# A change to a kernel

A Trainium2 kernel in Tile for eight cores. Each change is traced through the code before it is run; then its result is given, and at the end why.

## The inputs

From the reference program:

~~~python
D_MODEL = 1024
BATCH = 1
SEQ = 128
DEPTH = 2
DEC_BATCH = 1
DEC_SEQ = 512
PAST_LEN = 128
GRID_W = 64
N_HEADS = 16
N_KV_HEADS = 4
HEAD_DIM = D_MODEL // N_HEADS
AXIS_DIM = HEAD_DIM // 2
ROPE_THETA = 10000.0
Q_BLOCK = 128
N_ATTN_LAYERS = (DEPTH + 1) // 2
N_CONV_LAYERS = DEPTH // 2
CONV_W = 3
PEER_HEADS = 8
N_KEYS = 128
N_EXPERTS = N_KEYS * N_KEYS
D_KEY = 256
D_KEY_HALF = D_KEY // 2
PEER_TOPK = 16
TOK_BLOCK = 128
N_MOD = 6
EPS = 1e-6
kernel_name = "hybrid_dit_gqa_shortconv_peer_step"
_drawn_inputs = setup_float32
def setup_float32(seed: int = 0) -> dict:
    key = jax.random.key(0)
    ks = jax.random.split(key, 24)
    f32 = jnp.float32
    D = D_MODEL
    nrm = lambda k, shape, s: jax.random.normal(k, shape, f32) * s
    qkv_cols = (N_HEADS + 2 * N_KV_HEADS) * HEAD_DIM
    return {
        "x_prompt": nrm(ks[0], (BATCH, SEQ, D), 1.0),
        "x_sample": nrm(ks[1], (DEC_BATCH, DEC_SEQ, D), 1.0),
        "cache_k": nrm(ks[2], (DEC_BATCH, N_ATTN_LAYERS, PAST_LEN, N_KV_HEADS, HEAD_DIM), 1.0),
        "cache_v": nrm(ks[3], (DEC_BATCH, N_ATTN_LAYERS, PAST_LEN, N_KV_HEADS, HEAD_DIM), 1.0),
        "c": nrm(ks[4], (DEC_BATCH, D), 1.0),
        "c_ctx": nrm(ks[5], (D,), 1.0),
        "w_ada": nrm(ks[6], (DEPTH, D, N_MOD * D), 0.5 * D ** -0.5),
        "b_ada": nrm(ks[7], (DEPTH, N_MOD * D), 0.02),
        "norm_mix": 1.0 + nrm(ks[8], (DEPTH, D), 0.02),
        "norm_ffn": 1.0 + nrm(ks[9], (DEPTH, D), 0.02),
        "norm_final": 1.0 + nrm(ks[10], (D,), 0.02),
        "w_qkv": nrm(ks[11], (N_ATTN_LAYERS, D, qkv_cols), D ** -0.5),
        "q_gain": 1.0 + nrm(ks[12], (N_ATTN_LAYERS, HEAD_DIM), 0.02),
        "k_gain": 1.0 + nrm(ks[13], (N_ATTN_LAYERS, HEAD_DIM), 0.02),
        "w_o": nrm(ks[14], (N_ATTN_LAYERS, N_HEADS * HEAD_DIM, D), (N_HEADS * HEAD_DIM) ** -0.5),
        "w_bcx": nrm(ks[15], (N_CONV_LAYERS, D, 3 * D), D ** -0.5),
        "conv_w": nrm(ks[16], (N_CONV_LAYERS, CONV_W, D), CONV_W ** -0.5),
        "conv_b": nrm(ks[17], (N_CONV_LAYERS, D), 0.02),
        "w_conv_out": nrm(ks[18], (N_CONV_LAYERS, D, D), D ** -0.5),
        "w_pq": nrm(ks[19], (DEPTH, D, PEER_HEADS * D_KEY), D ** -0.5),
        "sub_keys": nrm(ks[20], (DEPTH, PEER_HEADS, 2, N_KEYS, D_KEY_HALF), D_KEY_HALF ** -0.5),
        "u_exp": nrm(ks[21], (DEPTH, N_EXPERTS, D), D ** -0.5),
        "v_exp": nrm(ks[22], (DEPTH, N_EXPERTS, D), PEER_HEADS ** -0.5),
    }
def setup_float32(seed=0):
    import zlib
    import numpy as np
    out = dict(_drawn_inputs(seed))
    spreads = {}
    factors = {'cache_k': 5.233,
     'cache_v': 4.45,
     'norm_mix': 2.99,
     'norm_ffn': 4.348,
     'norm_final': 8.329,
     'q_gain': 8.0,
     'k_gain': 2.833,
     'conv_b': 27.588}
    for name, (base, spread) in spreads.items():
        noise = np.random.default_rng([zlib.crc32(name.encode()), seed]).standard_normal(out[name].shape)
        drawn = base * np.exp(spread * noise) if base else spread * noise
        out[name] = __import__('jax').numpy.asarray(drawn.astype(out[name].dtype))
    for name, factor in factors.items():
        out[name] = (out[name] * factor).astype(out[name].dtype)
    return out
def setup_inputs():
    return {k: jnp.asarray(v).astype(jnp.bfloat16) for k, v in setup_float32(0).items()}
~~~

## The kernel

This version passes the check below. Parts that the changes do not touch are left out, as marked.

~~~python
from contextlib import ExitStack
import numpy as np
import ml_dtypes
import concourse.bass as bass
import concourse.tile as tile
from concourse import mybir
from concourse.kernels.custom_comms.mesh import (
    tile_mesh_allgather_device,
    tile_mesh_alltoall_device,
    tile_mesh_reducescatter_device,
)
F32 = mybir.dt.float32
BF = mybir.dt.bfloat16
I32 = mybir.dt.int32
U16 = mybir.dt.uint16
ACTF = mybir.ActivationFunctionType
OP = mybir.AluOpType
AX = mybir.AxisListType
GROUPS = [list(range(8))]
CORES = ("core_a", "core_b", "hbm")
EPS = 1e-6
TL, TS, TP = 80, 64, 16
BLOCKS = [(0, 1, 16), (1, 1, 8), (2, 1, 5), (3, 1, 4), (4, 1, 3), (5, 3, 2), (8, 8, 1)]
NC_ = 50
def input_shard_spec():
    return {
        "x_prompt": (None, CORES, None),
        "x_sample": (None, CORES, None),
        "w_ada": (None, None, CORES),
        "b_ada": (None, CORES),
        "u_exp": (None, CORES, None),
        "v_exp": (None, CORES, None),
    }
def const_tables():
    bf = ml_dtypes.bfloat16
    eye = np.eye(128, dtype=np.float32)
# ... lines 37 to 47 left out
    iota = np.tile(np.arange(128, dtype=np.float32), (128, 1))
# ... lines 49 to 65 left out
class K:
    pass
def kernel(tc, ins, outs):
    with ExitStack() as es:
        body(es, tc, ins, outs)
def body(es, tc, ins, outs):
    nc = tc.nc
    mm = nc.tensor.matmul
# ... lines 74 to 78 left out
    wp = es.enter_context(tc.sbuf_pool(name="wp", bufs=8))
# ... lines 80 to 82 left out
    def big(shape, dt=F32):
        return psb.tile(shape, dt, tag="big", name="big")
    def small(shape, dt=F32, tag=None):
        if tag is not None:
            return pss.tile(shape, dt, tag=tag, name="sm")
        flip[0] ^= 1
        return pss.tile(shape, dt, tag="sm" if flip[0] or fix[0] else "su", name="sm")
    def pu_tile(shape, dt):
        return pss.tile(shape, dt, tag="su", name="su")
    flip, fix = [0], [0]
    nc.scalar.preload_act_table(ACTF.Silu)
    rows = const.tile([96, 128], BF, name="rows")
    rows_c = const.tile([16, 128], BF, name="rows_c")
    nc.sync.dma_start(out=rows_c[0:8, :], in_=ins["c"][:, :].rearrange("a (r p) -> (a r) p", p=128))
    nc.sync.dma_start(out=rows_c[8:16, :], in_=ins["c_ctx"][:].rearrange("(r p) -> r p", p=128))
    cb = const.tile([128, 6, 128], BF, name="cb")
    nc.sync.dma_start(out=cb[:], in_=cb_d[:, :].rearrange("p (a b) -> p a b", a=6))
    eye, onesm, blkm, rotm, iota, iota1 = (cb[:, i, :] for i in range(6))
    wada = {}
    def load_wada(l, after=None):
        wada[l] = []
        for kk in range(2):
            t = wp.tile([128, 4, 768], BF, tag="w", name="wada")
            if after is not None:
                hold(t[0:1, 0, 0:1], after)
            nc.sync.dma_start(
                out=t[:], in_=ins["w_ada"][l, kk * 512:kk * 512 + 512, :].rearrange("(k p) n -> p k n", p=128)
            )
            wada[l].append(t)
    xin = const.tile([80, 1024], BF, tag="skT", name="xin")
    nc.sync.dma_start(out=xin[0:64, :], in_=ins["x_sample"][0, :, :])
    nc.sync.dma_start(out=xin[64:80, :], in_=ins["x_prompt"][0, :, :])
    brow = const.tile([1, 2, 768], BF, name="brow")
# ... lines 116 to 118 left out
    def load_sk(l, after=None):
        t = const.tile([128, 16, 128], BF, tag="skn", name="skn")
        if after is not None:
            hold(t[0:1, 0, 0:1], after)
        nc.sync.dma_start(out=t[:], in_=ins["sub_keys"][l, :, :, :, :].rearrange("h c n d -> n (h c) d"))
        skn[l] = t
    def make_skT(l):
        t = const.tile([128, 16, 128], BF, tag="skT", name="skT")
        for b in range(4):
            ps = small([128, 4, 128], BF)
            for j in range(4):
                nc.tensor.transpose(ps[:, j, :], skn[l][:, b * 4 + j, :], eye)
            nc.any.tensor_copy(t[:, b * 4:b * 4 + 4, :], ps[:])
        skT[l] = t
    def hold(t, after):
        nc.gpsimd.tensor_copy(t, after)
    def load_w(src, after=None):
        t = wp.tile([128, 8, 512], BF, tag="w", name="w")
        if after is not None:
            hold(t[0:1, 0, 0:1], after)
        nc.sync.dma_start(out=t[:], in_=src.rearrange("(k p) n -> p k n", p=128))
        return t
    eyef = const.tile([128, 128], F32, name="eyef")
    nc.vector.tensor_copy(eyef[:], eye)
    nc.vector.memset(rows[:], 0.0)
    ones2 = const.tile([1, 4], BF, name="ones2")
    nc.vector.memset(ones2[:, 0:2], 1.0)
    nc.vector.memset(ones2[:, 2:4], 0.0)
    mski = const.tile([80, 2], I32, name="mski")
# ... lines 148 to 150 left out
    tab = const.tile([128, 128], F32, name="tab")
    cosb = lambda n: tab[:, 0:64].unsqueeze(1).to_broadcast([128, n, 64])
    sinb = lambda n: tab[:, 64:128].unsqueeze(1).to_broadcast([128, n, 64])
    cols = const.tile([128, 96], F32, name="cols")
    rps = small([128, 96], BF)
    nc.tensor.transpose(rps[:, 0:16], rows_c[:], eye[0:16, 0:16])
    scf = const.tile([128, 8, 2], F32, name="scf")
    nc.scalar.activation(scf[:], rps[:, 0:16].rearrange("p (c k) -> p k c", c=2), ACTF.Silu)
    tc.keep_in_program_order(nc.scalar.preload_act_table_set("natural_log_exp_and_others"))
    sc = const.tile([128, 8, 4], BF, name="sc")
# ... lines 161 to 164 left out
    def mods_send(l):
        ps = small([128, 6, 4])
        for m in range(6):
            mm(ps[:, m, :], lhsT=brow[0:1, l, m * 128:(m + 1) * 128], rhs=ones2[0:1, :], start=True, stop=False)
            for k in range(8):
                mm(ps[:, m, :], lhsT=wada[l][k // 4][:, k % 4, m * 128:(m + 1) * 128], rhs=sc[:, k, :], start=False, stop=k == 7)
        mlo = act2.tile([128, 6, 2], F32, name="mlo")
        nc.vector.tensor_copy(mlo[:], ps[:, :, 2:4])
        mcol = act2.tile([128, 6, 2], F32, name="mcol")
        nc.vector.tensor_tensor(mcol[:], ps[:, :, 0:2], mlo[:], OP.add)
        pt = small([12, 128])
        nc.tensor.transpose(pt[:], mcol[:].rearrange("p a b -> p (a b)"), eyef[:])
        mrow = act2.tile([12, 128], F32, name="mrow")
        nc.vector.tensor_copy(mrow[:], pt[:])
        mall = act2.tile([12, 8, 128], F32, name="mall", bufs=1)
        tile_mesh_allgather_device(tc, mall[:], mrow[:], "R p f -> S p R f", replica_groups=GROUPS)
        mods[l] = mall[:]
    def mods_take(l):
        mall = mods[l]
        arrived["mods"] = mall[0:1, 0, 0:1]
        pm = small([128, 8, 12])
        for r in range(8):
            nc.tensor.transpose(pm[:, r, :], mall[:, r, :], eyef[0:12, 0:12])
        md = const.tile([128, 6, 8, 2], F32, tag="md%d" % l, name="md")
        nc.vector.tensor_copy(md[:].rearrange("p a b c -> p (a b c)"), pm[:].rearrange("p a b -> p (a b)"))
        mods[l] = md
    x = const.tile([128, 8, 80], F32, name="x")
# ... lines 192 to 195 left out
    epst = const.tile([128, 1], F32, name="epst")
    nc.vector.memset(epst[:], EPS)
    def rsqrt(out, ms):
        nc.scalar.activation(out, ms, ACTF.Ln, bias=epst[:, 0:1])
        nc.scalar.activation(out, out, ACTF.Exp, scale=-0.5)
    HALVES = (slice(0, 4), slice(4, 8))
    def stats(c0=0, c1=80):
        n = c1 - c0
        sq = act2.tile([128, 8, n], BF, tag="sq", name="sq", bufs=1)
        for s in HALVES:
            nc.scalar.activation(sq[:, s, :], x[:, s, c0:c1], ACTF.Square)
        ps = small([128, n])
        for k in range(8):
            mm(ps[:], lhsT=onesm, rhs=sq[:, k, :], start=k == 0, stop=k == 7)
        rstd = act2.tile([128, n], F32, tag="rstd", name="rstd")
        rsqrt(rstd[:], ps[:])
        return rstd
    def norm(A, B, split=False, c0=0, c1=80, rstd=None):
        n = c1 - c0
        xn = act2.tile([128, 8, n], F32, tag="xn", name="xn", bufs=1)
        h = act2.tile([128, 8, n], BF, tag="h", name="h")
        for s in HALVES:
            xs = x[:, s, c0:c1]
            if B is None:
                nc.vector.tensor_tensor(xn[:, s, :], xs, A[:, s].unsqueeze(2).to_broadcast([128, 4, n]), OP.mult)
            else:
                modop(xn[:, s, :], xs, A[:, s, :], OP.mult, c0, c1)
        if rstd is None:
            rstd = stats(c0, c1)
        hl = act2.tile([128, 8, 80], BF, name="hl", bufs=1) if split else None
        for s in HALVES:
            rb = rstd[:].unsqueeze(1).to_broadcast([128, 4, n])
            if B is None:
                nc.vector.tensor_tensor(h[:, s, :], xn[:, s, :], rb, OP.mult)
                continue
            nc.vector.tensor_tensor(xn[:, s, :], xn[:, s, :], rb, OP.mult)
            if split:
                modop(xn[:, s, :], xn[:, s, :], B[:, s, :], OP.add, c0, c1)
                nc.scalar.copy(h[:, s, :], xn[:, s, :])
                nc.vector.tensor_tensor(hl[:, s, :], xn[:, s, :], h[:, s, :], OP.subtract)
            else:
                modop(h[:, s, :], xn[:, s, :], B[:, s, :], OP.add, c0, c1)
        return (h, hl) if split else h
    def segs(c0, c1):
        return [(a, b, c) for a, b, c in ((c0, min(c1, 64), 0), (max(c0, 64), c1, 1)) if a < b]
    def modop(out, in0, m, op, c0=0, c1=80):
        for a, b, c in segs(c0, c1):
            n = m.shape[1]
            i0 = in0[:, :, a - c0:b - c0]
            nc.vector.tensor_tensor(out[:, :, a - c0:b - c0], i0, m[:, :, c:c + 1].to_broadcast([128, n, b - a]), op)
# ... lines 246 to 251 left out
    for half in range(2):
        nc.scalar.dma_start(out=rows[88:89, half * 64:half * 64 + 64], in_=ins["q_gain"][:, :])
        nc.scalar.dma_start(out=rows[89:90, half * 64:half * 64 + 64], in_=ins["k_gain"][:, :])
    nc.sync.dma_start(out=tab[:], in_=tab_d[bass.ds(pid_s, 1), :, :].rearrange("a p t -> (a p) t"))
    mods_send(0)
    mods_take(0)
    wkv, *wqs = [load_w(ins["w_qkv"][0, :, i * 512:(i + 1) * 512], arrived["mods"]) for i in (2, 0, 1)]
    load_sk(0, arrived["mods"])
    ck = const.tile([128, 256], BF, name="ck")
    cv = const.tile([128, 256], BF, name="cv")
    nc.sync.dma_start(out=ck[:], in_=ins["cache_k"][0, 0, :, :, :].rearrange("t g d -> t (g d)"))
    nc.sync.dma_start(out=cv[:], in_=ins["cache_v"][0, 0, :, :, :].rearrange("t g d -> t (g d)"))
    ci = const.tile([80, 128 + NC_], I32, name="ci")
# ... lines 265 to 276 left out
    def make_ab(l, mix):
        md = mods[l]
        o = 0 if mix else 3
        nw = (nmix if mix else nffn)[l]
        a = const.tile([128, 8, 2], F32, tag="a%d%d" % (l, mix), name="a_s")
        nc.vector.scalar_tensor_tensor(
            out=a[:], in0=md[:, o + 1, :, :], scalar=1.0, in1=nw.unsqueeze(2).to_broadcast([128, 8, 2]), op0=OP.add, op1=OP.mult
        )
        return a[:], md[:, o, :, :], md[:, o + 2, :, :]
    def proj(w, lcols, rhs, ps, rhs2=None):
        for j, get in enumerate(lcols):
            for k in range(8):
                last = mm(ps[:, j, :], lhsT=get(w, k), rhs=rhs[:, k, :], start=k == 0, stop=k == 7 and rhs2 is None)
                if rhs2 is not None:
                    mm(ps[:, j, :], lhsT=get(w, k), rhs=rhs2[:, k, :], start=False, stop=k == 7)
        return last
    std4 = [lambda w, k, j=j: w[:, k, j * 128:(j + 1) * 128] for j in range(4)]
    def residual(p, G, k0, n, c0=0, c1=80):
        tmp = act2.tile([128, n, c1 - c0], F32, tag="rtmp", name="rtmp")
        modop(tmp, p, G[:, k0:k0 + n, :], OP.mult, c0, c1)
        xv = x[:, k0:k0 + n, c0:c1]
        nc.vector.tensor_tensor(xv, xv, tmp[:], OP.add)
    Am, Bm, Gm = make_ab(0, True)
    h, hl = norm(Am, Bm, split=True, rstd=rstd0)
    with ExitStack() as a_es:
        ap = a_es.enter_context(tc.sbuf_pool(name="attn", bufs=1))
        ap2 = a_es.enter_context(tc.sbuf_pool(name="attn2", bufs=3))
        pk = small([128, 2, 80])
# ... lines 305 to 307 left out
        def headnorm(src, gain, dst):
            n = dst.shape[1]
            sq = ap2.tile([128, n, 80], BF, tag="hsq%d" % n, name="hsq")
            nc.scalar.activation(sq[:], src, ACTF.Square)
            ps = small([128, n, 80])
            mm(ps[:], lhsT=blkm, rhs=sq[:], start=True, stop=True)
            r = ap2.tile([128, n, 80], F32, tag="hr%d" % n, name="hr")
            rsqrt(r[:], ps[:])
            nc.vector.scalar_tensor_tensor(out=dst, in0=src, scalar=gain, in1=r[:], op0=OP.mult, op1=OP.mult)
        def split(src, hi, lo):
            nc.scalar.copy(hi, src)
            nc.vector.tensor_tensor(lo, src, hi, OP.subtract)
        def rope(qn, n):
            nh = ap2.tile([128, n, 64], BF, tag="nh%d" % n, name="nh")
            nl = ap2.tile([128, n, 64], BF, tag="nl%d" % n, name="nl")
            split(qn[:, :, 0:64], nh[:], nl[:])
            ps = small([128, n, 64])
            mm(ps[:], lhsT=rotm, rhs=nh[:], start=True, stop=False)
            mm(ps[:], lhsT=rotm, rhs=nl[:], start=False, stop=True)
            t1 = ap2.tile([128, n, 64], F32, tag="t1%d" % n, name="t1")
            t2 = ap2.tile([128, n, 64], F32, tag="t2%d" % n, name="t2")
            nc.vector.tensor_tensor(t2[:], qn[:, :, 0:64], cosb(n), OP.mult)
            nc.vector.tensor_tensor(t1[:], ps[:], sinb(n), OP.mult)
            nc.vector.tensor_tensor(qn[:, :, 0:64], t1[:], t2[:], OP.add)
        kv = ap.tile([128, 6, 80], BF, name="kv")
        nc.scalar.copy(kv[:, 4:6, :], pvv[:])
        kn = ap2.tile([128, 2, 80], F32, name="kn")
# ... lines 335 to 337 left out
        KV = ap.tile([128, 8, 6, 80], BF, name="KV")
        tile_mesh_allgather_device(tc, KV[:], kv[:], "R p a t -> S p R a t", replica_groups=GROUPS)
        got = KV[0:1, 0, 0, 0:1]
        keep = arrived["kv1"] = const.tile([1, 1], BF, name="keep")[:]
        nc.gpsimd.tensor_copy(keep, got)
        wo = []
        for b in range(2):
            t = wp.tile([128, 8, 512], BF, tag="w", name="wo")
# ... lines 346 to 353 left out
        qS = ap.tile([128, 2, 8, 64], BF, name="qS")
        qP = ap.tile([128, 2, 8, 16], BF, name="qP")
        for p in range(2):
            pq = small([128, 4, 80])
            wqp = ap.tile([128, 8, 512], BF, name="wqp", bufs=2)
# ... lines 359 to 364 left out
            qn = ap2.tile([128, 4, 80], F32, name="qn")
            headnorm(pq[:], qg, qn[:])
            rope(qn[:], 4)
            ts = slice(p * 4, p * 4 + 4)
            split(qn[:, :, 0:64], qS[:, 0, ts, :], qS[:, 1, ts, :])
            split(qn[:, :, 64:80], qP[:, 0, ts, :], qP[:, 1, ts, :])
        ckT = ap.tile([128, 2, 128], BF, name="ckT")
        pc = small([128, 2, 128], BF)
        for i in range(2):
            nc.tensor.transpose(pc[:, i, :], ck[:, i * 128:i * 128 + 128], eye)
        nc.vector.tensor_copy(ckT[:], pc[:])
        make_skT(0)
        kP = ap.tile([128, 6, 8, 16], BF, name="kP")
        nc.vector.tensor_copy(kP[:], KV[:, :, :, 64:80].rearrange("p r a t -> p a r t"))
        vS = ap.tile([128, 2, 8, 64], BF, name="vS")
        nc.scalar.copy(vS[:], KV[:, :, 4:6, 0:64].rearrange("p r a t -> p a r t"))
        V = ap.tile([128, 4, 2, 128], BF, name="V")
        Vp = ap.tile([128, 2, 128], BF, name="Vp")
        kf = ap.tile([128, 2, 128], BF, name="kf")
        oT = ap.tile([128, 8, 80], BF, name="oT")
        flat = lambda v: v.rearrange("p a b -> p (a b)")
        def values():
            for kt in range(4):
                pv = small([128, 2, 128], BF)
                for i in range(2):
                    nc.tensor.transpose(pv[:, i, :], flat(vS[:, i, 2 * kt:2 * kt + 2, :]), eye)
                nc.scalar.copy(V[:, kt, :, :], pv[:])
            pv = small([128, 2, 128], BF)
            for i in range(2):
                nc.tensor.transpose(pv[:, i, :], flat(kP[:, 4 + i, :, :]), eye)
            nc.scalar.copy(Vp[:], pv[:])
            pv = small([128, 2, 128])
            for m in range(2):
                for c in range(2):
                    mm(pv[:, m, :], lhsT=flat(kP[:, 2 * c + m, :, :]), rhs=eye, start=c == 0, stop=c == 1)
            nc.vector.tensor_copy(kf[:], pv[:])
            nc.sync.dma_start(out=outs[3][0, 0, :, :, :].rearrange("t g d -> t (g d)"), in_=flat(Vp[:]))
            nc.sync.dma_start(out=outs[2][0, 0, :, :, :].rearrange("t g d -> t (g d)"), in_=flat(kf[:]))
        def softmax_a(S, P):
            mx = ap2.tile([P.shape[0], 3], F32, tag="mx%d" % P.shape[0], name="mx")
            nc.vector.reduce_max(mx[:, 0:1], S, AX.X, negate=True)
            nc.scalar.activation(P, S, ACTF.Exp, bias=mx[:, 0:1], accum_out=mx[:, 1:2])
            return mx
        def softmax_b(mx, P):
            nc.vector.reciprocal(mx[:, 2:3], mx[:, 1:2])
            nc.vector.tensor_scalar(P, P, mx[:, 2:3], None, OP.mult)
        class Sample:
            def __init__(self, m, rp, a):
                self.m, self.rp, self.a = m, rp, a
            def scores(self):
                m, sl, t0 = self.m, slice(self.a * 64, self.a * 64 + 64), self.m * 4 + self.rp * 2
                self.S = S = big([128, 640])
                lq = [flat(qS[sl, c, t0:t0 + 2, :]) for c in range(2)]
                mm(S[:, 0:512], lhsT=lq[0], rhs=KV[sl, :, m, 0:64], start=True, stop=False)
                mm(S[:, 0:512], lhsT=lq[0], rhs=KV[sl, :, 2 + m, 0:64], start=False, stop=False)
                mm(S[:, 0:512], lhsT=lq[1], rhs=KV[sl, :, m, 0:64], start=False, stop=True)
                mm(S[:, 512:640], lhsT=lq[0], rhs=ckT[sl, m, :], start=True, stop=False)
                mm(S[:, 512:640], lhsT=lq[1], rhs=ckT[sl, m, :], start=False, stop=True)
            def soft_a(self):
                self.P = ap2.tile([128, 640], BF, name="P")
                self.mx = softmax_a(self.S[:], self.P[:])
            def turn(self):
                softmax_b(self.mx, self.P[:])
                self.pT = small([128, 5, 128], BF, "sm")
                for kt in range(5):
                    nc.tensor.transpose(self.pT[:, kt, :], self.P[:, kt * 128:(kt + 1) * 128], eye)
            def turned(self):
                self.PT = ap2.tile([128, 5, 128], BF, name="PT")
                nc.scalar.copy(self.PT[:], self.pT[:])
            def values(self, pos):
                m, sl, t0 = self.m, slice(self.a * 64, self.a * 64 + 64), self.m * 4 + self.rp * 2
                if self.a == 0:
                    pos["s"] = small([128, 128], F32, "su")
                po = pos["s"]
                mm(po[sl, :], lhsT=V[:, 0, m, sl], rhs=self.PT[:, 0, :], start=True, stop=True)
                for kt in range(5):
                    lv = V[:, kt, m, sl] if kt < 4 else cv[:, m * 128 + self.a * 64:m * 128 + self.a * 64 + 64]
                    mm(po[sl, :], lhsT=lv, rhs=self.PT[:, kt, :], start=kt == 0, stop=kt == 4)
                if self.a == 1:
                    nc.vector.tensor_copy(oT[:, t0:t0 + 2, 0:64], po[:].rearrange("q (a b) -> q a b", a=2))
        class Prompt:
            def __init__(self, m, a):
                self.m, self.a, self.sl = m, a, slice(a * 64, a * 64 + 64)
            def scores(self):
                m, sl = self.m, self.sl
                self.S = small([64, 128], F32, "su")
                for i, (cq, ckk) in enumerate(((0, 0), (0, 2), (1, 0))):
                    mm(
                        self.S[:], lhsT=flat(qP[sl, cq, m * 4:m * 4 + 4, :]), rhs=flat(kP[sl, ckk + m, :, :]),
                        start=i == 0, stop=i == 2,
                    )
            def soft_a(self):
                self.P = ap2.tile([64, 128], BF, name="Pp")
                self.mx = softmax_a(self.S[:], self.P[:])
            def turn(self):
                softmax_b(self.mx, self.P[:])
                self.pT = small([128, 64], BF, "sm")
                nc.tensor.transpose(self.pT[:], self.P[:], eye[0:64, 0:64])
            def turned(self):
                self.PT = ap2.tile([128, 64], BF, name="PTp")
                nc.scalar.copy(self.PT[:], self.pT[:])
            def values(self, pos):
                po = small([128, 64], F32, "su")
                mm(po[self.sl, :], lhsT=Vp[:, self.m, self.sl], rhs=self.PT[:], start=True, stop=True)
                nc.vector.tensor_copy(
                    oT[self.sl, self.m * 4:self.m * 4 + 4, 64:80], po[self.sl, :].rearrange("q (a b) -> q a b", a=4)
                )
        items = []
        for m in range(2):
            for rp in range(2):
                items += [Sample(m, rp, 0), Sample(m, rp, 1), Prompt(m, rp)]
        ET = mybir.EngineType
        with tc.manual_schedule(engines={ET.PE, ET.DVE, ET.Activation}):
            items[0].scores()
            items[1].scores()
            items[0].soft_a()
            values()
            items[2].scores()
            pos = {}
            for i, it in enumerate(items):
                if i + 1 < len(items):
                    items[i + 1].soft_a()
                if i + 3 < len(items):
                    items[i + 3].scores()
                it.turn()
                it.turned()
                if i > 0:
                    items[i - 1].values(pos)
            items[-1].values(pos)
# ... lines 494 to 497 left out
    def peer(l, Af, Bf, Gf, got, after_v=None):
        wpq = [load_w(ins["w_pq"][l, :, i * 512:(i + 1) * 512], got) for i in range(4)]
        Vt = []
        un = []
        for i in range(16):
            t = wp.tile([128, 1024], BF, tag="un", name="un", bufs=4)
            if i < 3:
                hold(t[0:1, 0:1], got)
            nc.sync.dma_start(out=t[:], in_=ins["u_exp"][l, i * 128:(i + 1) * 128, :])
            un.append(t)
        fix[0] = 1
        h = norm(Af, Bf)
        H = work.tile([128, 8, 8, 80], BF, tag="H", name="H")
        tile_mesh_allgather_device(tc, H[:], h[:], "R p k t -> S p R k t", replica_groups=GROUPS)
        ga = work.tile([128, 16, 2, 8, 40], BF, tag="ga", name="ga")
        Grs = []
        with tc.sbuf_pool(name="route%d" % l, bufs=1) as rp, tc.sbuf_pool(name="route2%d" % l, bufs=2) as rp2:
            qT = rp.tile([128, 16, 80], BF, name="qT")
# ... lines 516 to 519 left out
            sE = work.tile([80, 16, 128], F32, tag="Gs1", name="sE")
# ... lines 521 to 531 left out
            v = rp.tile([80, 16, 16], F32, name="v")
            for m in range(16):
                tmp = rp2.tile([80, 128], F32, name="mrt")
# ... lines 535 to 537 left out
            idx = rp.tile([80, 8, 2, 16], I32, name="idx")
# ... lines 539 to 541 left out
            idf = rp.tile([80, 8, 2, 16], F32, name="idf")
# ... lines 543 to 545 left out
            cand = rp.tile([80, 8, NC_], F32, name="cand")
            ce = rp.tile([80, 8, NC_], F32, name="ce")
# ... lines 548 to 567 left out
            w16 = rp.tile([80, 8, 16], F32, name="w16")
            for hh in range(8):
                tmp = rp2.tile([80, NC_], F32, name="mrt2")
# ... lines 571 to 574 left out
            pe = rp.tile(sh3, F32, name="pe")
            nc.vector.tensor_tensor(pe[:], cand[:], w16[:, :, 0:1].to_broadcast(sh3), OP.subtract)
            nc.scalar.activation(pe[:], pe[:], ACTF.Exp)
            msk = rp.tile(sh3, F32, name="msk")
            nc.vector.tensor_tensor(msk[:], cand[:], w16[:, :, 15:16].to_broadcast(sh3), OP.is_ge)
            nc.vector.tensor_tensor(pe[:], pe[:], msk[:], OP.mult)
            Z = rp.tile([80, 8, 2], F32, name="Z")
            nc.vector.tensor_reduce(Z[:, :, 0:1], pe[:], AX.X, OP.add)
            nc.vector.reciprocal(Z[:, :, 1:2], Z[:, :, 0:1])
            key = rp.tile(sh3, I32, name="key")
# ... lines 585 to 589 left out
            kw = rp.tile([80, 128], F32, name="kw")
            for hh in range(8):
                tmp = rp2.tile([80, NC_], F32, name="mrt2")
# ... lines 593 to 597 left out
            iu = rp.tile([80, 2, 128], U16, name="iu")
            nc.vector.tensor_scalar(iu[:, 0, :], hi, 7, None, OP.logical_shift_right)
            nc.vector.tensor_scalar(iu[:, 1, :], hi, 127, None, OP.bitwise_and)
            sl3 = rp.tile([80, 3, 128], BF, name="sl3")
# ... lines 602 to 606 left out
            slT = rp.tile([128, 3, 80], BF, name="slT")
            nc.vector.tensor_copy(slT[:], pst[:])
            for hf in range(2):
                Gs = work.tile([128, 8, 16, 40], BF, tag="Gs%d" % hf, name="Gs")
                gsv = Gs[:].rearrange("p s i t -> p (s i) t")
                for t8 in range(5):
                    t0 = hf * 40 + t8 * 8
                    sh = [128, 8, 128]
                    A8 = rp2.tile(sh, BF, name="A8")
                    B8 = rp2.tile(sh, BF, name="B8")
# ... lines 617 to 620 left out
                    for t4 in range(2):
                        ps = small([128, 4, 128])
                        for tt in range(t4 * 4, t4 * 4 + 4):
                            mm(ps[:, tt - t4 * 4, :], lhsT=B8[:, tt, :], rhs=A8[:, tt, :], start=True, stop=True)
                        nc.scalar.copy(gsv[:, :, t8 * 8 + t4 * 4:t8 * 8 + t4 * 4 + 4], ps[:].rearrange("p t n -> p n t"))
                Gr = work.tile([128, 8, 16, 40], BF, tag=("Gr0", "H")[hf], name="Gr")
                Grs.append(Gr)
                tile_mesh_alltoall_device(tc, Gr[:], Gs[:], "R p S i t -> S p R i t", replica_groups=GROUPS)
        for i in range(16):
            pu = pu_tile([128, 8, 128], BF)
            for k in range(8):
                nc.tensor.transpose(pu[:, k, :], un[i][:, k * 128:(k + 1) * 128], eye)
            ut = wp.tile([128, 8, 128], BF, tag="ut", name="ut", bufs=3)
            nc.any.tensor_copy(ut[:], pu[:])
            pa = big([128, 2, 512])
            for k in range(8):
                for hf in range(2):
# ... lines 638 to 641 left out
            if i in (1, 3, 5, 7):
                c = i // 2
                vt = wp.tile([128, 16, 256], BF, tag="w", name="vt")
# ... lines 645 to 654 left out
        for hf in range(2):
            for i in range(0, 16, 2):
                gv = ga[:, i:i + 2, hf, :, :]
                nc.vector.tensor_tensor(gv, gv, Grs[hf][:, :, i:i + 2, :].rearrange("p r i t -> p i r t"), OP.mult)
            Pb = work.tile([128, 8, 8, 40], BF, tag="Gs%d" % hf, name="Pb")
            for dtc in range(8):
                po = big([128, 320])
                for i in range(16):
                    mmi = mm(
# ... lines 664 to 669 left out
            Mr = act2.tile([128, 8, 40], BF, name="Mr")
# ... lines 671 to 674 left out
    work = es.enter_context(tc.sbuf_pool(name="work", bufs=1))
    Af, Bf, Gf = make_ab(0, False)
    wbcx, wco = [], []
    def load_conv(step, after):
        for i in ((2, 4, 3, 5)[step:step + 1] if step < 4 else (0, 1)):
            t = wp.tile([128, 8, 512], BF, tag="w", name="w")
            if after is not None:
                nc.scalar.copy(t[0:1, 0, 0:1], after)
            nc.sync.dma_start(out=t[:], in_=ins["w_bcx"][0, :, i * 512:(i + 1) * 512].rearrange("(k p) n -> p k n", p=128))
            wbcx.append(t)
        if step == 4:
            wco.append(load_w(ins["w_conv_out"][0, :, 0:512]))
            load_sk(1)
# ... lines 688 to 695 left out
    with ExitStack() as c_es:
        cp = c_es.enter_context(tc.sbuf_pool(name="conv", bufs=1))
        u = cp.tile([128, 8, 84], F32, name="u")
        ed = cp.tile([128, 8, 4], BF, name="ed")
        E = cp.tile([128, 10, 8, 4], BF, name="E")
        nc.vector.memset(E[:], 0.0)
        nc.vector.memset(u[:], 0.0)
        cacc = cp.tile([128, 8, 82], F32, name="cacc")
        ct = cp.tile([128, 8, 82], F32, name="ct")
        for b in range(2):
# ... lines 706 to 709 left out
            gc = cp.tile([128, 4, 80], F32, tag="gc%d" % b, name="gc")
# ... lines 711 to 726 left out
        keep = arrived["edge"] = const.tile([1, 1], BF, name="keep1")[:]
# ... lines 728 to 730 left out
        et = cp.tile([128, 8, 4], F32, name="et")
# ... lines 732 to 734 left out
        z = cp.tile([128, 8, 80], BF, name="z")
# ... lines 736 to 745 left out
    Af, Bf, Gf = make_ab(1, False)
    def finish(hf):
        c0 = hf * 40
        y = norm(nfin, None, c0=c0, c1=c0 + 40)
        py = small([40, 8, 128], BF)
        for k in range(8):
            nc.tensor.transpose(py[:, k, :], y[:, k, :], eye)
        yt = work.tile([40, 1024], BF, tag="Gr0", name="yt")
        nc.vector.tensor_copy(yt[:], py[:].rearrange("p a b -> p (a b)"))
        Y = work.tile([40, 8, 1024], BF, tag=("H", "ga")[hf], name="Y")
        tile_mesh_allgather_device(tc, Y[:], yt[:], "R p f -> S p R f", replica_groups=GROUPS)
        ys = outs[1][0, :, :].rearrange("(r t) d -> t r d", r=8)
        if hf == 0:
            nc.sync.dma_start(out=ys[0:40, :, :], in_=Y[:])
        else:
            nc.sync.dma_start(out=ys[40:64, :, :], in_=Y[0:24, :, :])
            nc.scalar.dma_start(out=outs[0][0, :, :].rearrange("(r t) d -> t r d", r=8), in_=Y[24:40, :, :])
# ... lines 763 to 766 left out
~~~

## The check

Each version is built for the chip and then run in the instruction-level simulator with its race detector on. The run must end, and the outputs must be finite and agree with the reference within bounds. A version can fail by a data race, a semaphore race, a deadlock, NaN or inf, wrong values, a read of memory that it has not written, or a refusal by the build. The simulator fills memory that was never written with NaN and refuses most reads of bytes that still belong to an earlier tile. Tile gives a tile its slot at its first write; tiles of one tag take their slots in the order in which the code first writes them, while other ready work may be reordered; a deadlock over slots is found when the kernel is built.

## Change 1, to the kernel above

~~~diff
--- before.py
+++ after.py
@@ -116,6 +116,23 @@
     nc.sync.dma_start(out=brow[:], in_=ins["b_ada"][:, :].unsqueeze(0))
     load_wada(0)
     skn, skT = {}, {}
+    early = es.enter_context(tc.sbuf_pool(name="early", bufs=1))
+    utE = {0: [], 1: []}
+    def u_tile(l, i):
+        t = wp.tile([128, 1024], BF, tag="un", name="un", bufs=4)
+        nc.sync.dma_start(out=t[:], in_=ins["u_exp"][l, i * 128:(i + 1) * 128, :])
+        return t
+    def u_early(l, n):
+        hold_ = None
+        for i in range(n):
+            if i % 5 == 0:
+                hold_ = early.tile([128, 5, 8, 128], BF, tag=("Gs0", "Gr0")[i // 5], name="utE")
+            t = u_tile(l, i)
+            pu = pu_tile([128, 8, 128], BF)
+            for k in range(8):
+                nc.tensor.transpose(pu[:, k, :], t[:, k * 128:(k + 1) * 128], eye)
+            nc.any.tensor_copy(hold_[:, i % 5, :, :], pu[:])
+            utE[l].append(hold_[:, i % 5, :, :])
     def load_sk(l, after=None):
         t = const.tile([128, 16, 128], BF, tag="skn", name="skn")
         if after is not None:
@@ -254,6 +271,7 @@
         nc.scalar.dma_start(out=rows[89:90, half * 64:half * 64 + 64], in_=ins["k_gain"][:, :])
     nc.sync.dma_start(out=tab[:], in_=tab_d[bass.ds(pid_s, 1), :, :].rearrange("a p t -> (a p) t"))
     mods_send(0)
+    u_early(0, 7)
     mods_take(0)
     wkv, *wqs = [load_w(ins["w_qkv"][0, :, i * 512:(i + 1) * 512], arrived["mods"]) for i in (2, 0, 1)]
     load_sk(0, arrived["mods"])
@@ -300,7 +318,7 @@
     h, hl = norm(Am, Bm, split=True, rstd=rstd0)
     with ExitStack() as a_es:
         ap = a_es.enter_context(tc.sbuf_pool(name="attn", bufs=1))
-        ap2 = a_es.enter_context(tc.sbuf_pool(name="attn2", bufs=3))
+        ap2 = a_es.enter_context(tc.sbuf_pool(name="attn2", bufs=2))
         pk = small([128, 2, 80])
         proj(wkv, std4[0:2], h, pk, hl)
         pvv = small([128, 2, 80])
@@ -400,97 +418,107 @@
             nc.vector.tensor_copy(kf[:], pv[:])
             nc.sync.dma_start(out=outs[3][0, 0, :, :, :].rearrange("t g d -> t (g d)"), in_=flat(Vp[:]))
             nc.sync.dma_start(out=outs[2][0, 0, :, :, :].rearrange("t g d -> t (g d)"), in_=flat(kf[:]))
-        def softmax_a(S, P):
-            mx = ap2.tile([P.shape[0], 3], F32, tag="mx%d" % P.shape[0], name="mx")
-            nc.vector.reduce_max(mx[:, 0:1], S, AX.X, negate=True)
-            nc.scalar.activation(P, S, ACTF.Exp, bias=mx[:, 0:1], accum_out=mx[:, 1:2])
-            return mx
-        def softmax_b(mx, P):
-            nc.vector.reciprocal(mx[:, 2:3], mx[:, 1:2])
-            nc.vector.tensor_scalar(P, P, mx[:, 2:3], None, OP.mult)
+        def sums(mx, n):
+            if n == 2:
+                nc.vector.tensor_tensor(mx[:, 4:6], mx[:, 4:6], mx[:, 6:8], OP.add)
+            nc.vector.reciprocal(mx[:, 4:6], mx[:, 4:6])
+        A2 = [slice(0, 64), slice(64, 128)]
         class Sample:
-            def __init__(self, m, rp, a):
-                self.m, self.rp, self.a = m, rp, a
+            def __init__(self, m, rp):
+                self.m, self.rp, self.t0 = m, rp, m * 4 + rp * 2
             def scores(self):
-                m, sl, t0 = self.m, slice(self.a * 64, self.a * 64 + 64), self.m * 4 + self.rp * 2
-                self.S = S = big([128, 640])
-                lq = [flat(qS[sl, c, t0:t0 + 2, :]) for c in range(2)]
-                mm(S[:, 0:512], lhsT=lq[0], rhs=KV[sl, :, m, 0:64], start=True, stop=False)
-                mm(S[:, 0:512], lhsT=lq[0], rhs=KV[sl, :, 2 + m, 0:64], start=False, stop=False)
-                mm(S[:, 0:512], lhsT=lq[1], rhs=KV[sl, :, m, 0:64], start=False, stop=True)
-                mm(S[:, 512:640], lhsT=lq[0], rhs=ckT[sl, m, :], start=True, stop=False)
-                mm(S[:, 512:640], lhsT=lq[1], rhs=ckT[sl, m, :], start=False, stop=True)
+                m, t0 = self.m, self.t0
+                self.S, self.C = big([128, 2, 512]), small([128, 2, 128], F32, "su")
+                for a, sl in enumerate(A2):
+                    S, C = self.S[:, a, :], self.C[:, a, :]
+                    lq = [flat(qS[sl, c, t0:t0 + 2, :]) for c in range(2)]
+                    mm(S, lhsT=lq[0], rhs=KV[sl, :, m, 0:64], start=True, stop=False)
+                    mm(S, lhsT=lq[0], rhs=KV[sl, :, 2 + m, 0:64], start=False, stop=False)
+                    mm(S, lhsT=lq[1], rhs=KV[sl, :, m, 0:64], start=False, stop=True)
+                    mm(C, lhsT=lq[0], rhs=ckT[sl, m, :], start=True, stop=False)
+                    mm(C, lhsT=lq[1], rhs=ckT[sl, m, :], start=False, stop=True)
             def soft_a(self):
-                self.P = ap2.tile([128, 640], BF, name="P")
-                self.mx = softmax_a(self.S[:], self.P[:])
+                self.P = ap2.tile([128, 2, 640], BF, name="P")
+                mx = self.mx = ap2.tile([128, 8], F32, name="mx")
+                nc.vector.reduce_max(mx[:, 2:4], self.C[:], AX.X, negate=True)
+                nc.vector.reduce_max(mx[:, 0:2], self.S[:], AX.X, negate=True)
+                nc.vector.tensor_tensor(mx[:, 0:2], mx[:, 0:2], mx[:, 2:4], OP.min)
+                for a in range(2):
+                    P = self.P[:, a, :]
+                    nc.scalar.activation(P[:, 0:512], self.S[:, a, :], ACTF.Exp, bias=mx[:, a:a + 1], accum_out=mx[:, 4 + a:5 + a])
+                    nc.scalar.activation(P[:, 512:640], self.C[:, a, :], ACTF.Exp, bias=mx[:, a:a + 1], accum_out=mx[:, 6 + a:7 + a])
             def turn(self):
-                softmax_b(self.mx, self.P[:])
-                self.pT = small([128, 5, 128], BF, "sm")
-                for kt in range(5):
-                    nc.tensor.transpose(self.pT[:, kt, :], self.P[:, kt * 128:(kt + 1) * 128], eye)
+                sums(self.mx, 2)
+                self.pT = []
+                for a in range(2):
+                    P = self.P[:, a, :]
+                    nc.vector.tensor_scalar(P, P, self.mx[:, 4 + a:5 + a], None, OP.mult)
+                    pT = small([128, 5, 128], BF, "sm")
+                    for kt in range(5):
+                        nc.tensor.transpose(pT[:, kt, :], P[:, kt * 128:(kt + 1) * 128], eye)
+                    self.pT.append(pT)
             def turned(self):
-                self.PT = ap2.tile([128, 5, 128], BF, name="PT")
+                self.PT = ap2.tile([128, 2, 5, 128], BF, name="PT")
+                for a in range(2):
+                    nc.scalar.copy(self.PT[:, a, :, :], self.pT[a][:])
+            def values(self):
+                m = self.m
+                po = small([128, 128], F32, "su")
+                for a, sl in enumerate(A2):
+                    for kt in range(5):
+                        lv = V[:, kt, m, sl] if kt < 4 else cv[:, m * 128 + a * 64:m * 128 + a * 64 + 64]
+                        mm(po[sl, :], lhsT=lv, rhs=self.PT[:, a, kt, :], start=kt == 0, stop=kt == 4)
+                nc.vector.tensor_copy(oT[:, self.t0:self.t0 + 2, 0:64], po[:].rearrange("q (a b) -> q a b", a=2))
+        class Prompt:
+            def __init__(self, m):
+                self.m = m
+            def scores(self):
+                m = self.m
+                self.S = small([64, 2, 128], F32, "su")
+                for a, sl in enumerate(A2):
+                    for i, (cq, ckk) in enumerate(((0, 0), (0, 2), (1, 0))):
+                        mm(
+                            self.S[:, a, :], lhsT=flat(qP[sl, cq, m * 4:m * 4 + 4, :]), rhs=flat(kP[sl, ckk + m, :, :]),
+                            start=i == 0, stop=i == 2,
+                        )
+            def soft_a(self):
+                self.P = ap2.tile([64, 2, 128], BF, name="Pp")
+                mx = self.mx = ap2.tile([64, 6], F32, name="mxp")
+                nc.vector.reduce_max(mx[:, 0:2], self.S[:], AX.X, negate=True)
+                for a in range(2):
+                    nc.scalar.activation(self.P[:, a, :], self.S[:, a, :], ACTF.Exp, bias=mx[:, a:a + 1], accum_out=mx[:, 4 + a:5 + a])
+            def turn(self):
+                sums(self.mx, 1)
+                self.pT = small([128, 2, 64], BF, "sm")
+                for a in range(2):
+                    P = self.P[:, a, :]
+                    nc.vector.tensor_scalar(P, P, self.mx[:, 4 + a:5 + a], None, OP.mult)
+                    nc.tensor.transpose(self.pT[:, a, :], P, eye[0:64, 0:64])
+            def turned(self):
+                self.PT = ap2.tile([128, 2, 64], BF, name="PTp")
                 nc.scalar.copy(self.PT[:], self.pT[:])
-            def values(self, pos):
-                m, sl, t0 = self.m, slice(self.a * 64, self.a * 64 + 64), self.m * 4 + self.rp * 2
-                if self.a == 0:
-                    pos["s"] = small([128, 128], F32, "su")
-                po = pos["s"]
-                mm(po[sl, :], lhsT=V[:, 0, m, sl], rhs=self.PT[:, 0, :], start=True, stop=True)
-                for kt in range(5):
-                    lv = V[:, kt, m, sl] if kt < 4 else cv[:, m * 128 + self.a * 64:m * 128 + self.a * 64 + 64]
-                    mm(po[sl, :], lhsT=lv, rhs=self.PT[:, kt, :], start=kt == 0, stop=kt == 4)
-                if self.a == 1:
-                    nc.vector.tensor_copy(oT[:, t0:t0 + 2, 0:64], po[:].rearrange("q (a b) -> q a b", a=2))
-        class Prompt:
-            def __init__(self, m, a):
-                self.m, self.a, self.sl = m, a, slice(a * 64, a * 64 + 64)
-            def scores(self):
-                m, sl = self.m, self.sl
-                self.S = small([64, 128], F32, "su")
-                for i, (cq, ckk) in enumerate(((0, 0), (0, 2), (1, 0))):
-                    mm(
-                        self.S[:], lhsT=flat(qP[sl, cq, m * 4:m * 4 + 4, :]), rhs=flat(kP[sl, ckk + m, :, :]),
-                        start=i == 0, stop=i == 2,
-                    )
-            def soft_a(self):
-                self.P = ap2.tile([64, 128], BF, name="Pp")
-                self.mx = softmax_a(self.S[:], self.P[:])
-            def turn(self):
-                softmax_b(self.mx, self.P[:])
-                self.pT = small([128, 64], BF, "sm")
-                nc.tensor.transpose(self.pT[:], self.P[:], eye[0:64, 0:64])
-            def turned(self):
-                self.PT = ap2.tile([128, 64], BF, name="PTp")
-                nc.scalar.copy(self.PT[:], self.pT[:])
-            def values(self, pos):
+            def values(self):
                 po = small([128, 64], F32, "su")
-                mm(po[self.sl, :], lhsT=Vp[:, self.m, self.sl], rhs=self.PT[:], start=True, stop=True)
-                nc.vector.tensor_copy(
-                    oT[self.sl, self.m * 4:self.m * 4 + 4, 64:80], po[self.sl, :].rearrange("q (a b) -> q a b", a=4)
-                )
-        items = []
-        for m in range(2):
-            for rp in range(2):
-                items += [Sample(m, rp, 0), Sample(m, rp, 1), Prompt(m, rp)]
+                for a, sl in enumerate(A2):
+                    mm(po[sl, :], lhsT=Vp[:, self.m, sl], rhs=self.PT[:, a, :], start=True, stop=True)
+                nc.vector.tensor_copy(oT[:, self.m * 4:self.m * 4 + 4, 64:80], po[:].rearrange("q (a b) -> q a b", a=4))
+        items = [Sample(0, 0), Sample(0, 1), Prompt(0), Sample(1, 0), Prompt(1), Sample(1, 1)]
         ET = mybir.EngineType
         with tc.manual_schedule(engines={ET.PE, ET.DVE, ET.Activation}):
             items[0].scores()
             items[1].scores()
             items[0].soft_a()
             values()
-            items[2].scores()
-            pos = {}
             for i, it in enumerate(items):
                 if i + 1 < len(items):
                     items[i + 1].soft_a()
-                if i + 3 < len(items):
-                    items[i + 3].scores()
+                if i + 2 < len(items):
+                    items[i + 2].scores()
                 it.turn()
                 it.turned()
                 if i > 0:
-                    items[i - 1].values(pos)
-            items[-1].values(pos)
+                    items[i - 1].values()
+            items[-1].values()
         for b in range(2):
             pr = small([128, 4, 80])
             proj(wo[b], std4, oT, pr)
@@ -498,13 +526,8 @@
     def peer(l, Af, Bf, Gf, got, after_v=None):
         wpq = [load_w(ins["w_pq"][l, :, i * 512:(i + 1) * 512], got) for i in range(4)]
         Vt = []
-        un = []
-        for i in range(16):
-            t = wp.tile([128, 1024], BF, tag="un", name="un", bufs=4)
-            if i < 3:
-                hold(t[0:1, 0:1], got)
-            nc.sync.dma_start(out=t[:], in_=ins["u_exp"][l, i * 128:(i + 1) * 128, :])
-            un.append(t)
+        n_early = len(utE[l])
+        un = [u_tile(l, i) if i >= n_early else None for i in range(16)]
         fix[0] = 1
         h = norm(Af, Bf)
         H = work.tile([128, 8, 8, 80], BF, tag="H", name="H")
@@ -607,7 +630,7 @@
             slT = rp.tile([128, 3, 80], BF, name="slT")
             nc.vector.tensor_copy(slT[:], pst[:])
             for hf in range(2):
-                Gs = work.tile([128, 8, 16, 40], BF, tag="Gs%d" % hf, name="Gs")
+                Gs = (early, work)[hf].tile([128, 8, 16, 40], BF, tag="Gs%d" % hf, name="Gs")
                 gsv = Gs[:].rearrange("p s i t -> p (s i) t")
                 for t8 in range(5):
                     t0 = hf * 40 + t8 * 8
@@ -623,15 +646,18 @@
                         for tt in range(t4 * 4, t4 * 4 + 4):
                             mm(ps[:, tt - t4 * 4, :], lhsT=B8[:, tt, :], rhs=A8[:, tt, :], start=True, stop=True)
                         nc.scalar.copy(gsv[:, :, t8 * 8 + t4 * 4:t8 * 8 + t4 * 4 + 4], ps[:].rearrange("p t n -> p n t"))
-                Gr = work.tile([128, 8, 16, 40], BF, tag=("Gr0", "H")[hf], name="Gr")
+                Gr = (early, work)[hf].tile([128, 8, 16, 40], BF, tag=("Gr0", "H")[hf], name="Gr")
                 Grs.append(Gr)
                 tile_mesh_alltoall_device(tc, Gr[:], Gs[:], "R p S i t -> S p R i t", replica_groups=GROUPS)
         for i in range(16):
-            pu = pu_tile([128, 8, 128], BF)
-            for k in range(8):
-                nc.tensor.transpose(pu[:, k, :], un[i][:, k * 128:(k + 1) * 128], eye)
-            ut = wp.tile([128, 8, 128], BF, tag="ut", name="ut", bufs=3)
-            nc.any.tensor_copy(ut[:], pu[:])
+            if i < n_early:
+                ut = utE[l][i]
+            else:
+                pu = pu_tile([128, 8, 128], BF)
+                for k in range(8):
+                    nc.tensor.transpose(pu[:, k, :], un[i][:, k * 128:(k + 1) * 128], eye)
+                ut = wp.tile([128, 8, 128], BF, tag="ut", name="ut", bufs=3)[:]
+                nc.any.tensor_copy(ut, pu[:])
             pa = big([128, 2, 512])
             for k in range(8):
                 for hf in range(2):
@@ -656,7 +682,7 @@
             for i in range(0, 16, 2):
                 gv = ga[:, i:i + 2, hf, :, :]
                 nc.vector.tensor_tensor(gv, gv, Grs[hf][:, :, i:i + 2, :].rearrange("p r i t -> p i r t"), OP.mult)
-            Pb = work.tile([128, 8, 8, 40], BF, tag="Gs%d" % hf, name="Pb")
+            Pb = (early, work)[hf].tile([128, 8, 8, 40], BF, tag="Gs%d" % hf, name="Pb")
             for dtc in range(8):
                 po = big([128, 320])
                 for i in range(16):
@@ -743,6 +769,7 @@
             pr = small([128, 4, 80])
             proj(wco[b], std4, z, pr)
             residual(pr, Gm, b * 4, 4)
+    u_early(1, 10)
     Af, Bf, Gf = make_ab(1, False)
     def finish(hf):
         c0 = hf * 40
@@ -750,7 +777,7 @@
         py = small([40, 8, 128], BF)
         for k in range(8):
             nc.tensor.transpose(py[:, k, :], y[:, k, :], eye)
-        yt = work.tile([40, 1024], BF, tag="Gr0", name="yt")
+        yt = early.tile([40, 1024], BF, tag="Gr0", name="yt")
         nc.vector.tensor_copy(yt[:], py[:].rearrange("p a b -> p (a b)"))
         Y = work.tile([40, 8, 1024], BF, tag=("H", "ga")[hf], name="Y")
         tile_mesh_allgather_device(tc, Y[:], yt[:], "R p f -> S p R f", replica_groups=GROUPS)
~~~

### Trace

1. Hunks in order.
- A new pool `early` (bufs=1, tags Gs0 and Gr0, 10240 B each), `u_tile` (tag un, 4 slots) and `u_early` (PSUM tag su).
- `u_early(0, 7)` after `mods_send(0)`.
- `attn2` bufs 3 to 2.
- Attention items hold both 64-partition halves `a`: S `big([128,2,512])`, C su, Prompt S `[64,2,128]` su, two pT in sm, wider P, PT and mx, lookahead 2, and the zeroth matmul in `values` removed.
- `peer`: un only for i >= n_early, holds dropped; Gs, Gr and Pb of hf 0 go to `early`; the loop uses `utE`.
- `u_early(1, 10)` after the conv layer; `yt` goes to `early` Gr0.

2. Early tiles. For l=0, i=0..4 fill the Gs0 tile and i=5,6 fill slices 0 and 1 of the Gr0 tile. For l=1, i=0..9 fill both. Each slice is 8*128*2 = 2048 B, five make 10240 B, and Gs is 8*16*40*2 = 10240 B. Only slices appended to `utE` are read, so the unwritten slices 2..4 of Gr0 in layer 0 are never touched. `eye` comes from the earlier `cb` DMA. `wp`, `pss` and `pu_tile` exist before the first call.

3. Does `Gs` of hf 0 deadlock on its slot? It is written in routing, while utE's last readers are the `pa` matmuls later in the code. Those need H, `utE` and a big slot; no printed line makes them need Gs. The stalled `ps` matmuls sit in sm (fix[0]=1), while `pa` uses big and `pu` uses su, so ready `pa` work can be placed first. Slots i=0..4 then free Gs0 and the rest free Gr0. Within Gs0 the order is utE, Gs, Pb, utE, Gs, Pb, each released by reads that do not need its successor. The old Gr on tag H already waits for all sixteen `pa` rounds in the same way. Lines 638-641 and 645-654 are left out; the printed part shows no cycle.

4. un: layer 0 loads i=7..15 through four slots, freed by transposes in index order, so i=11 waits for i=7. `un[i]` is None only where `i < n_early`, and that branch does not read it. The removed `hold` writes only delayed DMAs; the DMA is now the first writer.

5. Space. Attention gains 20480 B from `early`. In `attn2`, one buffer of the rope and headnorm tags is saved: 6272 + 3136 = 9408 B. P and PT grow from 3840 to 5120 B each, Pp and PTp by 384 B together. The net is roughly +14 KB. The bufs of `act2` and other pools are in lines left out, so the total cannot be formed.

6. Attention slots. The old code held `pos["s"]` in su from i=1 to i=2 while `scores` of item 5 took su, so pool `pss` has at least 2 bufs per tag. It also had two S in big before `soft_a`.
- Start: C0 and C1 take su; `soft_a(0)` frees C0; each su pv in `values()` is copied out before the next su pv.
- i=0: `soft_a(1)` frees C1, Prompt 2 takes su; two pT take sm and `turned` reads both.
- i=2: `soft_a(3)` frees C3, Prompt 4 takes one su, po1 the other.
- i=5: only po4 and then po5.
P of item 3 is written at i=2, after P0 was last read at i=0. PT of item 3 is written at i=3, after `values(0)` at i=1. Two slots suffice throughout.

7. Softmax arithmetic. `mx[:,0:2]` is -max(S) and `mx[:,2:4]` is -max(C); the `min` is the negated joint maximum. Sums go to columns 4+a and 6+a, added and inverted before use. Prompt fills 4:6 only and calls `sums(.., 1)`, reading no unwritten column. Keys 0..511 pair with V and 512..639 with `cv`. `oT[:, .., 64:80]` receives both halves, since po writes partitions 0-63 and 64-127.

8. has_written. In C both halves share one bank. Half 0 is finished (start, stop) before half 1 starts, so clearing bits loses no open sum. Removing the extra `start=True, stop=True` matmul in `values` changes nothing, since kt=0 starts the group again. po's halves use all 128 contraction rows and differ only in output partitions, that is, in column tiles.

9. Row tiles. Prompt `scores` issues, into the one tile `self.S = small([64, 2, 128])`, 2*128*4 = 1024 B in one bank:
- a=0: three matmuls with `lhsT=flat(qP[0:64, ..])` and rhs `kP[0:64, ..]`, so array rows 0-63;
- a=1: three matmuls on partitions 64-127, so array rows 64-127.
All six write partitions 0-63 of that bank. Is a=0's third matmul ordered before a=1's first? They are adjacent on the tensor queue, with disjoint rows. The Trainium skill's page "PSUM — Partial Sum Buffer" states that different row tiles may not access one bank at the same time, that software must order them, and that such writes raise a collision (error at 4 or more fp32 columns; here there are 128). The page "TensorE: Matmul & The Clock Gate" shows matmuls on different row groups running together, starting about 4 ns apart. In-order start and completion therefore does not separate them. Tile gives two tensor instructions only queue order, which is not enough across row tiles. No semaphore and no full-row matmul stands between.

10. Did something removed keep this apart? The old Prompt had one `a` and one su tile of its own; Samples a=0 and a=1 each had their own big tile. Two live tiles never share a bank, so the halves never met. The merge takes that away.

11. Sample. S[:,0,:] and S[:,1,:] are 2048 B each, hence separate banks. C holds both halves in one bank: a=0's last C matmul is followed by three 512-column S matmuls on rows 64-127 before a=1's first C. Those three stream through the same rows first, so actual overlap is unlikely there, though no dependency guards it either. The Prompt pair has no such gap. Prompt's two transposes both use partitions 0-63, one row tile, so they add nothing.

12. Weighing. Slots, softmax values and early-tile lifetimes close on the printed lines; space stays partly unknown. The outstanding fault is the Prompt score pair: two row tiles writing one bank and quadrants back to back with nothing ordering them, on every schedule, since the manual schedule fixes that order. The forecast is a PSUM bank conflict reported as a race.

Verdict before the run: it fails with a data race (chance of passing: 22 in 100).

### Result

The version failed with a data race.

~~~text
concourse.bass_interp.WorkerRaceCondition: Worker process crashed during simulation: 1 (exit code 1), 2 (exit code 1), 3 (exit code 1), 4 (exit code 1), 5 (exit code 1), 7 (exit code 1), 8 (exit code 1)
Worker 1 raised bass_rust.PsumBankConflict: PSUM bank conflict (core 0): PE WRITE(sm_735) and the earlier PE WRITE(sm_735) both use PSUM bank 7, partitions 0-31, and nothing orders them: the earlier instruction is PE instruction #681 and engine PE is only synchronized with PE instructions through #661. PSUM collision: two Tensor Engine matmuls from different row tiles (stationary operands at SBUF partitions 0 and 64, tiling mode 64x128) write the same PSUM bank quadrant (partitions 0-127 and 0-127) without ordering. The PE array runs different row tiles of one tiling mode concurrently; on trn2 [cut]
Prior Instruction I-740 :  PE Matmult out=[dt.float32@sm_735_set:[[256, 128], [1, 128]]] in=[dt.bfloat16@ckT_694_set:[[256, 64], [1, 128]], dt.bfloat16@qS_506_set+512:[[1024, 64], [1, 128]]] start_tensor_calc=False stop_tensor_calc=True tile_size=(64, 128) tile_position=(0, 0) ldweights=False  layer=timed_kernel
Current Instruction I-744 :  PE Matmult out=[dt.float32@sm_735_set+128:[[256, 128], [1, 128]]] in=[dt.bfloat16@ckT_694_set+16384:[[256, 64], [1, 128]], dt.bfloat16@qS_506_set+65536:[[1024, 64], [1, 128]]] start_tensor_calc=True stop_tensor_calc=False tile_size=(64, 128) tile_position=(64, 0) ldweights=False  layer=timed_kernel
Prior Instruction Traceback:
File "kernel.py", line 70, in kernel
body(es, tc, ins, outs)
File "kernel.py", line 508, in body
items[0].scores()
File "kernel.py", line 439, in scores
mm(C, lhsT=lq[1], rhs=ckT[sl, m, :], start=False, stop=True)
~~~

## Trying a fix

Step 9 found this fault in Prompt `scores`; the message names its twin in `C`, which step 11 set aside. In `sm_735`, bank 7, `#681` is I-740, half 0's last `C` matmul at row 0; I-744 opens half 1 at row 64, and PE is synchronized only through `#661`. Both pairs need full-row operands.

~~~diff
--- before.py
+++ after.py
@@ -371,5 +371,6 @@
         load_wada(1, got)
         qS = ap.tile([128, 2, 8, 64], BF, name="qS")
-        qP = ap.tile([128, 2, 8, 16], BF, name="qP")
+        qP = ap.tile([128, 2, 2, 8, 16], BF, name="qP")
+        nc.vector.memset(qP[:], 0.0)
         for p in range(2):
             pq = small([128, 4, 80])
@@ -386,10 +387,13 @@
             ts = slice(p * 4, p * 4 + 4)
             split(qn[:, :, 0:64], qS[:, 0, ts, :], qS[:, 1, ts, :])
-            split(qn[:, :, 64:80], qP[:, 0, ts, :], qP[:, 1, ts, :])
-        ckT = ap.tile([128, 2, 128], BF, name="ckT")
+            for a, sl in enumerate((slice(0, 64), slice(64, 128))):
+                split(qn[sl, :, 64:80], qP[sl, a, 0, ts, :], qP[sl, a, 1, ts, :])
+        ckT = ap.tile([128, 2, 2, 128], BF, name="ckT")
+        nc.vector.memset(ckT[:], 0.0)
         pc = small([128, 2, 128], BF)
         for i in range(2):
             nc.tensor.transpose(pc[:, i, :], ck[:, i * 128:i * 128 + 128], eye)
-        nc.vector.tensor_copy(ckT[:], pc[:])
+        for a, sl in enumerate((slice(0, 64), slice(64, 128))):
+            nc.vector.tensor_copy(ckT[sl, :, a, :], pc[sl, :, :])
         make_skT(0)
         kP = ap.tile([128, 6, 8, 16], BF, name="kP")
@@ -431,11 +435,11 @@
                 self.S, self.C = big([128, 2, 512]), small([128, 2, 128], F32, "su")
                 for a, sl in enumerate(A2):
-                    S, C = self.S[:, a, :], self.C[:, a, :]
+                    S = self.S[:, a, :]
                     lq = [flat(qS[sl, c, t0:t0 + 2, :]) for c in range(2)]
                     mm(S, lhsT=lq[0], rhs=KV[sl, :, m, 0:64], start=True, stop=False)
                     mm(S, lhsT=lq[0], rhs=KV[sl, :, 2 + m, 0:64], start=False, stop=False)
                     mm(S, lhsT=lq[1], rhs=KV[sl, :, m, 0:64], start=False, stop=True)
-                    mm(C, lhsT=lq[0], rhs=ckT[sl, m, :], start=True, stop=False)
-                    mm(C, lhsT=lq[1], rhs=ckT[sl, m, :], start=False, stop=True)
+                for c in range(2):
+                    mm(self.C[:], lhsT=flat(qS[:, c, t0:t0 + 2, :]), rhs=ckT[:, m, :, :], start=c == 0, stop=c == 1)
             def soft_a(self):
                 self.P = ap2.tile([128, 2, 640], BF, name="P")
@@ -479,5 +483,5 @@
                     for i, (cq, ckk) in enumerate(((0, 0), (0, 2), (1, 0))):
                         mm(
-                            self.S[:, a, :], lhsT=flat(qP[sl, cq, m * 4:m * 4 + 4, :]), rhs=flat(kP[sl, ckk + m, :, :]),
+                            self.S[:, a, :], lhsT=flat(qP[:, a, cq, m * 4:m * 4 + 4, :]), rhs=flat(kP[:, ckk + m, :, :]),
                             start=i == 0, stop=i == 2,
                         )
~~~

Every matmul into `C` and into Prompt's `S` now contracts all 128 rows, and the zero half adds nothing, so no two row tiles meet in a bank; the PSUM slot count is unchanged. `qP` and `ckT` grow by 512 B each, 1024 B per partition. The failing version was built and run, so its slots and space closed, but the remaining room is not known. Later code, chiefly the early tiles in `peer`, may still hide a fault. A pass is likely. Chance of passing: 81 in 100.

The patched version passed the check.

The run confirms that full-row contractions remove the reported conflict and that the values and space still hold; the patched version was not run on a chip. The patch cures the fault rather than quieting the check. It gives up any overlap of the two halves' row tiles in the cache and Prompt scores, and 1024 B per partition. The `qP` hunks, for the Prompt pair, were not tested alone. Full-row operands are one cure and not a need: a PSUM tile of its own for each half, as before the change, also keeps the two row tiles out of one bank.

## Why change 1 failed

The rule comes from the Trainium skill's page "PSUM — Partial Sum Buffer": different row tiles must not write one bank and quadrant at the same time, and software must order them. Before the change, each Sample half wrote its cache scores into its own `big` tile and each Prompt half had its own `su` tile, so two live halves never shared a bank.

For the `C` pair, the three S matmuls in between make an overlap on a chip uncertain. The Prompt halves are back to back at 128 columns, where that page gives error 1004 for 4 or more, so a chip would likely be harmed (not run).

The trace in hindsight. The forecast was right about the kind of failure. Step 9 decided it by finding the row-tile rule, but applied it to the Prompt tile. Step 12, "The outstanding fault is the Prompt score pair", is false as to the place: the run stops on the C pair in `items[0].scores()`, which the code issues before any Prompt scores. Step 11 had seen that pair, correctly counting three S matmuls between and noting that "no dependency guards it", but set it aside because overlap looked unlikely; the checker asks for an order.

By the same rule the Prompt pair is a second fault, masked in that run; the patched version removes it with the zero-padded `qP[:, a, cq, ...]`. Step 3 rests on left-out lines 638–641 and 645–654. Reaching simulation settles the build doubts of steps 3, 5 and 6: space and slots.

To carry over. When a change merges matmul outputs into one PSUM tile, compare the operands' start partitions and contraction heights: different row tiles of one tiling mode writing one bank and quadrant need an explicit order, even with other matmuls of one of those row tiles issued in between. Otherwise give each row tile its own PSUM tile, or make the contractions full-row.
